# A change to a kernel

A Trainium2 kernel in raw Bass. Each change is traced through the code before it is run; then its result is given, and at the end why.

## The inputs

From the reference program:

~~~python
D_MODEL = 1024
BATCH = 1
SEQ = 256
DEPTH = 4
DEC_BATCH = 1
DEC_SEQ = 32
PAST_LEN = 512
CHUNK = 64
N_MIXERS = 3
N_POOL_LAYERS = (DEPTH + 2) // 3
N_ATTN_LAYERS = (DEPTH + 1) // 3
N_RWKV_LAYERS = DEPTH // 3
D_FF = 4 * D_MODEL
RMS_EPS = 1e-6
POOL_WINDOWS = (2, 4, 8, 16)
POOL_GROUPS = 4
POOL_GW = D_MODEL // POOL_GROUPS
POOL_HIST = max(POOL_WINDOWS) - 1
ATTN_HEADS = 8
ATTN_HEAD_DIM = D_MODEL // ATTN_HEADS
IDX_HEADS = 8
IDX_DIM = 64
TOPK_MAX = 256
ROPE_THETA = 500000.0
ROPE_FRACTION = 4
Q_BLOCK = 128
NEG_INF = -1e30
Q_W = ATTN_HEADS * ATTN_HEAD_DIM
OFF_K = Q_W
OFF_V = OFF_K + ATTN_HEAD_DIM
OFF_QI = OFF_V + ATTN_HEAD_DIM
OFF_KI = OFF_QI + IDX_HEADS * IDX_DIM
OFF_WI = OFF_KI + IDX_DIM
ATTN_IN_W = OFF_WI + IDX_HEADS
RWKV_HEAD = 64
RWKV_HEADS = D_MODEL // RWKV_HEAD
DECAY_LORA = 64
AAA_LORA = 64
GATE_LORA = 128
LNX_EPS = 64e-5
kernel_name = 'hybrid_pool_dsa_rwkv7_stream_step'
~~~

The reference program's inputs, by name, type and shape:

~~~text
x_prompt: float32 [1, 256, 1024]
x_sample: float32 [1, 32, 1024]
state_pool: float32 [2, 1, 15, 1024]
cache_k: float32 [1, 1, 512, 128]
cache_v: float32 [1, 1, 512, 128]
cache_kidx: float32 [1, 1, 512, 64]
state_shift: float32 [1, 1, 1, 1024]
state_wkv: float32 [1, 1, 16, 64, 64]
ln1_g: float32 [4, 1024]
ln2_g: float32 [4, 1024]
w_up: float32 [4, 1024, 4096]
w_down: float32 [4, 4096, 1024]
ln_f_g: float32 [1024]
pool_w: float32 [2, 4, 256, 256]
pool_scale: float32 [2, 1024]
attn_w_in: float32 [1, 1024, 1864]
attn_w_out: float32 [1, 1024, 1024]
rwkv_mix: float32 [1, 6, 1024]
rwkv_w0: float32 [1, 1024]
rwkv_w1: float32 [1, 1024, 64]
rwkv_w2: float32 [1, 64, 1024]
rwkv_a0: float32 [1, 1024]
rwkv_a1: float32 [1, 1024, 64]
rwkv_a2: float32 [1, 64, 1024]
rwkv_g1: float32 [1, 1024, 128]
rwkv_g2: float32 [1, 128, 1024]
rwkv_k_k: float32 [1, 1024]
rwkv_k_a: float32 [1, 1024]
rwkv_r_k: float32 [1, 16, 64]
rwkv_w_r: float32 [1, 1024, 1024]
rwkv_w_k: float32 [1, 1024, 1024]
rwkv_w_v: float32 [1, 1024, 1024]
rwkv_w_o: float32 [1, 1024, 1024]
rwkv_lnx_g: float32 [1, 1024]
rwkv_lnx_b: float32 [1, 1024]
~~~

## The kernel

This version passes the check below. Parts that the changes do not touch are left out, as marked.

~~~python
import concourse.bass as bass
from concourse import mybir
import numpy as np
F32, F32R = mybir.dt.float32, mybir.dt.float32r
ALU, ACT, AX = mybir.AluOpType, mybir.ActivationFunctionType, mybir.AxisListType
P = 128
D = 1024
C = D // P
SEQ, DEC = 256, 32
T = SEQ + DEC
PAST = 512
DEPTH = 4
FF = 4 * D
KT = 4
CW = 512
RAWS, SPLITS = 4, 2
# ... lines 17 to 29 left out
THETA = 500000.0
N = 64
CH = 32
NCH = T // CH
HEADS16 = D // N
KW = N + CH
# ... lines 36 to 47 left out
def shape_constants():
    pos = np.concatenate([np.arange(SEQ), PAST + np.arange(DEC)]).astype(np.float32)
    parts = {}
# ... lines 51 to 54 left out
    def rope(dim, block):
        half = dim // 4 // 2
        inv = np.float32(THETA) ** (-np.arange(half, dtype=np.float32) / np.float32(half))
# ... lines 58 to 68 left out
    parts["cos_i"], parts["sin_i"], parts["swap_i"] = rope(DI, DI)
    count = np.arange(HIST) + 1.0
# ... lines 71 to 77 stand in the diff
    parts["from_head"] = np.zeros((P, D))
    parts["from_head"][0:D // N] = to_head.transpose(1, 0, 2).reshape(D // N, D)
# ... lines 80 to 83 left out
    order, at = {}, 0
    for k, v in parts.items():
        order[k] = (at, v.shape[1])
        at += v.shape[1]
    return np.concatenate([v for v in parts.values()], axis=1).astype(np.float32), order
class Signal:
    def __init__(self, nc, name):
        self.sem, self.base = nc.alloc_semaphore(name), 0
    def at(self, k):
        return self.base + k
# ... lines 94 to 97 left out
        self.sem, self.n = nc.alloc_semaphore(name), 0
    def step(self, eng, ins):
        self.n += 1
        ins.then_inc(self.sem, 1)
        eng.wait_ge(self.sem, self.n)
def build(nc, A, O, const_order):
# ... lines 104 to 107 left out
    hi_at = raw_at + RAWS * KT * CW * 4
    lo_at = hi_at + SPLITS * KT * CW * 4
    work = lo_at + SPLITS * KT * CW * 4
    def at(name, offset, shape, dt=F32):
        return nc.alloc_sbuf_tensor_at(name, shape, dt, offset=offset)
    def unit(k):
        return work + k * UNIT
# ... lines 115 to 117 left out
        def take(self, name, shape, dt=F32):
            size = int(np.prod(shape[1:])) * 4
            t = at(name, self.next, shape, dt)
            self.next += (size + 31) // 32 * 32
            return t
# ... lines 123 to 128 left out
    ident, ones, head_ones = (fixed[:, k * P:(k + 1) * P] for k in range(3))
# ... lines 130 to 137 left out
    PS = nc.alloc_psum_tensor("PS", [P, 8, 512], F32)
# ... lines 139 to 141 left out
    consts = A["shape_constants"]
    def const_dram(name, rows=P):
        o, w = const_order[name]
        return consts[0:rows, o:o + w]
# ... lines 146 to 149 left out
    S = {n: Signal(nc, n) for n in (
# ... lines 151 to 153 left out
        "max_ready", "exp_ready", "prob_ready", "turned", "turned_out", "value_ready", "value_out", "taken",
        "repeated", "residual", "added", "pre_hi", "pre_lo", "lerp_ready", "in_hi",
# ... lines 156 to 162 stand in the diff
        return w[r0:r0 + KT * P, c0:c0 + width].rearrange("(k p) n -> p k n", p=P)
    chunks = []
# ... lines 165 to 167 left out
        for c0 in range(0, cols, CW):
# ... lines 169 to 215 left out
    def make_lo(dve, n, repeat=0, early=False):
        if n in split_early["lo"] or n >= len(chunks):
            return
        if early:
            split_early["lo"].add(n)
        width = chunks[n][1]
        dve.wait_ge(hi_made, n + 1)
        if repeat:
            nc.vector.tensor_tensor(w_lo[:, n % SPLITS, :, width:width + repeat],
                                    raw[:, n % RAWS, :, width - repeat:width],
                                    w_hi[:, n % SPLITS, :, width:width + repeat].bitcast(F32), ALU.subtract)
        nc.vector.tensor_tensor(w_lo[:, n % SPLITS, :, 0:width], raw[:, n % RAWS, :, 0:width],
                                w_hi[:, n % SPLITS, :, 0:width].bitcast(F32), ALU.subtract).then_inc(lo_made, 1)
    def use_chunk(slot, rhs_hi, rhs_lo, bank, first, last, width=CW, midway=None):
# ... lines 230 to 258 left out
    def norm_pe(pe, sq, bank=7):
# ... lines 260 to 263 left out
    def norm_dve(dve, gain, row, outs, bank=7):
# ... lines 265 to 282 left out
    after = dict(zip(STAGES, STAGES[1:]))
# ... lines 284 to 355 left out
        make_hi(act, end, early=True)
# ... lines 357 to 364 left out
        make_lo(dve, end, early=True)
# ... lines 366 to 374 left out
        load, pe_s, dve_s = S["stage_load"], S["stage_pe"], S["stage_dve"]
# ... lines 376 to 396 left out
                            .then_inc(S["load2"].sem, 16)
# ... lines 398 to 407 left out
                pe.wait_ge(S["load2"].sem, S["load2"].at(16 * (len(VEC_SOURCES) + 1)))
# ... lines 409 to 547 left out
    def project_residual(stage, key, src=None, halves=None, before=None, ready=None):
        a = first_chunk[key]
        act_s, dve_s = S["act2"], S["dve2"]
        with nc.Block() as block:
# ... lines 552 to 557 stand in the diff
                    before["act"](act)
                for k in () if halves else (0, KT):
# ... lines 560 to 592 left out
        squares_s, sum_s, inv_s, root_s, h_s, turned, tok_act, tok_dve, store = (S[n] for n in (
            "squares", "sum_ready", "var_ready", "rstd_ready", "h_ready", "turned", "act2", "dve2", "store"))
        parts = ((0, 2, P), (2, 3, DEC))
# ... lines 596 to 663 left out
        load, pe_s, dve_s, act_s, pool_s = (S[k] for k in ("stage_load", "stage_pe", "stage_dve", "stage_act",
                                                           "stage_pool"))
        in_hi, in_lo = S["in_hi"], S["in_lo"]
# ... lines 667 to 758 left out
                    sp.dma_start(O[2 + g][j, 0], rows[0:HIST, g, :]).then_inc(S["store"].sem, 16)
                sp.wait_ge(S["store"].sem, S["store"].at(32))
# ... lines 761 to 817 left out
        load, pe_s, dve_s, act_s, pool_s = (S[k] for k in ("stage_load", "stage_pe", "stage_dve", "stage_act",
                                                           "stage_pool"))
# ... lines 820 to 964 left out
                        .then_inc(S["store"].sem, 16)
                    sp.dma_start(O[5 + 2 * k][0, 0], tok[0:DEC, 2, :]).then_inc(S["store"].sem, 16)
# ... lines 967 to 1181 left out
                sp.wait_ge(S["store"].sem, S["store"].at(0))
    def stage_rwkv():
        a0 = first_chunk["rwkv_w_r"]
        load, pe_s, dve_s, act_s, pool_s = (S[k] for k in ("stage_load", "stage_pe", "stage_dve", "stage_act",
                                                           "stage_pool"))
# ... lines 1187 to 1190 left out
        bk = at("bk", unit(4), [P, 2, C, T])
# ... lines 1192 to 1197 left out
        ar = at("ar", unit(12), [P, 2, C, T])
# ... lines 1199 to 1212 left out
        HN = D // N
        to_head = at("to_head", unit(9) + 8192, [P, C, HN])
        g2 = at("gate_w2", hi_at, [P, D])
        inner = at("lora_inner", unit(14), [P, 3, T])
        last_decay = at("last_decay", unit(14) + 3456, [P, C, NCH])
        LAST = (SEQ, HS - 1)
        parts = ((1, 0, SEQ), (SEQ + 2, SEQ, DEC))
        lerp_s, in_hi, in_lo = S["lerp_ready"], S["in_hi"], S["in_lo"]
# ... lines 1221 to 1234 left out
                    sp.dma_start(dst[0:N, :], A[name][0]).then_inc(S["load2"].sem, 16)
                sp.dma_start(scan_keep[:, :], const_dram("scan_keep")).then_inc(S["load2"].sem, 16)
                sp.dma_start(to_head[:, :, :].rearrange("p c n -> p (c n)"), const_dram("to_head")) \
                    .then_inc(S["load2"].sem, 16)
# ... lines 1239 to 1241 left out
                        .then_inc(S["store"].sem, 16)
                load_ahead(sp, a0 + 5, a0 + 12)
                sp.wait_ge(S["store"].sem, S["store"].at(32))
# ... lines 1245 to 1279 left out
                        pe.wait_ge(S["load2"].sem, S["load2"].at(64))
# ... lines 1281 to 1480 left out
                def step(ins):
                    dve_own.step(dve, ins)
# ... lines 1483 to 1514 left out
        GT = 4 * CH
        PSLOTS, SSLOTS = SEQ // GT * HEADS16, HEADS16 // 4
        small_at = unit(14)
        v_tok, a_tok = at("v_tokens", hi_at, [P, PSLOTS, N]), at("a_tokens", hi_at + 8192, [P, PSLOTS, N])
        k_tok = at("k_tokens", hi_at + 16384, [P, PSLOTS, KW])
        b_tok = at("b_tokens", hi_at + 28672, [P, PSLOTS, KW])
        gram = at("gram", hi_at + 40960, [P, 2, PSLOTS, CH])
        inv = at("inverse", hi_at + 49152, [P, CH, CH])
        product = [at(f"product{i}", hi_at + 53248 + 1024 * i, [P, 256]) for i in range(2)]
        tail = Area(hi_at + 55296)
# ... lines 1525 to 1543 stand in the diff
        state_at.update({"s0": unit(7) + 6144, "s1": unit(10) + 16384})
# ... lines 1545 to 1553 stand in the diff
        def group(g):
            return slice(CH * g, CH * g + CH)
        tok_jobs = [(src, dst, g) for src, dst in ((v[:, :, :], v_tok), (ar[:, 0, :, :], a_tok), (t2[:, :, :], k_tok),
                                                   (t1[:, :, :], b_tok)) for g in range(2)]
        with nc.Block() as block:
# ... lines 1559 to 1565 stand in the diff
                sp.wait_ge(load.sem, load.at(48))
            @block.tensor
# ... lines 1568 to 1602 left out
            def _(dve):
# ... lines 1604 to 1610 stand in the diff
        act_s.close(5)
        dve_s.close(5)
        pool_s.close(1)
        (gram_a, gram_bc, gram_smp, masked_a, masked_bc, masked_smp, zeroed, inverted, spread_ak, based, applied, solved_out,
         applied_k, k_solved, carry_pe, carried, adds_pe, adds_out, y_own_out, step_pe, stepped, y_pe, y_out, rows_pe,
         rows_out, out_pe, out_made) = (S[n] for n in (
# ... lines 1617 to 1625 stand in the diff
            def slot(ng, half, c):
                return HEADS16 * ng + C * half + c
            @block.tensor
            def _(pe):
# ... lines 1630 to 1638 left out
                def gram_out(ng):
                    for c in range(C):
                        for g in range(4):
                            t = slice((4 * ng + g) * CH, (4 * ng + g + 1) * CH)
                            for kind in range(2):
                                for half in range(2):
                                    at0 = c * N + kind * CH
# ... lines 1646 to 1648 left out
                    mm.then_inc(gram_bc.sem, 1)
                def gram_sample():
                    t = slice(SEQ, T)
# ... lines 1652 to 1657 stand in the diff
                            f, c, at0 = half_of(h % 2), h // 2, h // 4 * P + N + kind * CH
                            mm = nc.tensor.matmul(PS[group(h % 4), 0, at0:at0 + CH], bk[f, kind, c, t], ar[f, 1, c, t],
                                                  start=True, stop=True)
                    mm.then_inc(gram_smp.sem, 1)
                def apply(diag, rhs, b, sig):
                    for s in range(8 * b, 8 * b + 8):
                        mm = nc.tensor.matmul(PS[:, 2 * b + s % 8 // 4, s % 4 * KW:(s % 4 + 1) * KW], diag[:, s, :],
                                              rhs[:, s, :], start=True, stop=True)
                    mm.then_inc(sig.sem, 1)
                def apply_sample(diag, rhs, bank, sig):
                    for s in range(SSLOTS):
                        mm = nc.tensor.matmul(PS[:, bank, s * KW:(s + 1) * KW], diag[:, s, :], rhs[:, s, :],
                                              start=True, stop=True)
                    mm.then_inc(sig.sem, 1)
                def carries(ng, q):
# ... lines 1673 to 1679 left out
                    mm.then_inc(carry_pe.sem, 1)
                def adds(ng, q):
# ... lines 1682 to 1694 left out
                    mm.then_inc(adds_pe.sem, 1)
                def sample_products(lhs, rhs, bank, at0, width):
                    for h in range(HEADS16):
                        col = at0 + h // 4 * width
# ... lines 1699 to 1743 stand in the diff
                    else:
                        pe.wait_ge(carried.sem, carried.at(i))
                    carries(ng, q)
                    if i:
                        pe.wait_ge(adds_out.sem, adds_out.at(i))
                        pe.wait_ge(y_own_out.sem, y_own_out.at(i))
                    adds(ng, q)
# ... lines 1751 to 1797 stand in the diff
            def _(pool):
                nc.gpsimd.memset(ak_diag[:, :, :], 0.0).then_inc(zeroed.sem, 1)
                nc.gpsimd.memset(x_diag[:, :, :], 0.0).then_inc(zeroed.sem, 1)
            @block.scalar
            def _(act):
                act.wait_ge(zeroed.sem, zeroed.at(1))
                act.wait_ge(masked_a.sem, masked_a.at(2))
                for g in range(4):
                    ins = nc.scalar.activation(ak_diag[group(g), :, group(g)], gram[group(g), 1, :, :], ACT.Copy)
# ... lines 1807 to 1814 stand in the diff
                                         PS[:, 2 * b:2 * b + 2, 0:4 * KW], ACT.Copy).then_inc(solved_out.sem, 1)
                banks = PS[:, 4:8, :]
                for i, (ng, q) in enumerate(quads()):
                    act.wait_ge(adds_pe.sem, adds_pe.at(i + 1))
                    nc.scalar.activation(add[:, 4 * ng:4 * ng + 4, 4 * q:4 * q + 4, :],
                                         banks[:, :, 0:4 * N].rearrange("p g (c n) -> p g c n", n=N), ACT.Copy) \
                        .then_inc(adds_out.sem, 1)
                    nc.scalar.activation(y[:, 4 * q:4 * q + 4, ng * GT:(ng + 1) * GT].rearrange("p c (g t) -> p g c t", t=CH),
# ... lines 1823 to 1835 stand in the diff
                nc.scalar.activation(y[:, :, SEQ:T].rearrange("p (i b) t -> p b i t", b=2),
                                     pair[:, :, 4 * N:4 * KW].rearrange("p b (i t) -> p b i t", t=CH), ACT.Copy) \
                    .then_inc(y_own_out.sem, 1)
                act.wait_ge(y_pe.sem, y_pe.at(2))
                for n in range(w_out, w_out + 2):
                    make_hi(act, n, early=True)
                for g in range(2):
                    act.wait_ge(out_pe.sem, out_pe.at(g + 1))
                    nc.scalar.activation(state_out[0:N, g, :].rearrange("p (b n) -> p b n", b=2),
# ... lines 1845 to 1851 stand in the diff
                sp.dma_start(from_head[0:HN, :, :].rearrange("p c n -> p (c n)"), const_dram("from_head", HN)) \
                    .then_inc(S["load2"].sem, 16)
                for g in range(2):
# ... lines 1855 to 1861 stand in the diff
                def step(ins):
                    dve_own.step(dve, ins)
                def substitute(x, first, end):
                    flat = x[:, :, :]
                    for s in range(first, end):
                        rows, cols = s, CH - 1 - s
                        tmp = product[s % 2][:, 0:rows * cols].rearrange("p (j t) -> p j t", t=cols)
                        step(V.tensor_tensor(tmp, flat[:, 0:s, s:s + 1].to_broadcast([P, rows, cols]),
                                             flat[:, s, s + 1:CH].unsqueeze(1).to_broadcast([P, rows, cols]), ALU.mult))
                        step(V.tensor_tensor(flat[:, 0:s, s + 1:CH], flat[:, 0:s, s + 1:CH], tmp, ALU.add))
                def diagonal(x):
                    step(V.memset(x[:, :, :].rearrange("p s t -> p (s t)")[:, 0:CH * CH:CH + 1], 1.0))
                for ng in range(2):
                    dve.wait_ge(gram_a.sem, gram_a.at(ng + 1))
                    V.tensor_tensor(gram[:, :, HEADS16 * ng:HEADS16 * (ng + 1), :],
                                    PS[:, 2 * ng:2 * ng + 2, :].rearrange("p b (s k n) -> p k (b s) n", k=2, n=CH),
# ... lines 1878 to 1884 stand in the diff
                        V.tensor_tensor(dst[:, HEADS16 * ng:HEADS16 * (ng + 1), N:KW],
                                        PS[:, 4 + 2 * ng:6 + 2 * ng, :].rearrange("p b (s k n) -> p k (b s) n", k=2, n=CH)
# ... lines 1887 to 1995 stand in the diff
            for q in range(2):
# ... lines 1997 to 2005 left out
            pe.wait_ge(S["load2"].sem, S["load2"].at(16))
            for q in range(2):
                for c in range(KT * q, KT * q + KT):
                    mm = nc.tensor.matmul(PS[:, c, 0:T], from_head[0:HN, c, :], var[0:HN, :], start=True, stop=True)
                mm.then_inc(spread_s.sem, 1)
# ... lines 2011 to 2013 left out
            ins.then_inc(S["gain_ready"].sem, 1)
# ... lines 2015 to 2022 left out
        def norm_heads_dve(dve):
# ... lines 2024 to 2033 left out
            V.reciprocal(var[0:HN, :], var[0:HN, :]).then_inc(inv_s_.sem, 1)
            dve.wait_ge(S["gain_ready"].sem, S["gain_ready"].at(1))
# ... lines 2036 to 2038 left out
            for q in range(2):
                dve.wait_ge(spread_s.sem, spread_s.at(q + 1))
                dve_own.step(dve, V.tensor_tensor(y[:, four(q), :], y[:, four(q), :], PS[:, four(q), 0:T], ALU.mult))
                V.tensor_tensor(y[:, four(q), :], y[:, four(q), :], bonus[:, four(q), :], ALU.add).then_inc(mixed_s.sem, 1)
# ... lines 2043 to 2052 stand in the diff
        key = stage.rstrip("0123")
        STAGE[key](*([int(stage[len(key):])] if key in ("mlp", "pool") else []))
# ... lines 2055 to 2066 left out
    constants, order = shape_constants()
# ... lines 2068 to 2077 left out
~~~

## The check

Each version is built for the chip and then run in the instruction-level simulator with its race detector on. The run must end, and the outputs must be finite and agree with the reference within bounds. A version can fail by a data race, a semaphore race, a deadlock, NaN or inf, wrong values, a read of memory that it has not written, or a refusal by the build. The simulator fills memory that was never written with NaN and refuses most reads of bytes that still belong to an earlier tile.

## Change 1, to the kernel above

~~~diff
--- before.py
+++ after.py
@@ -71,7 +71,7 @@
     parts["inv_count"] = np.broadcast_to(1.0 / count, (P, HIST))
     parts["scan_keep"] = np.broadcast_to((np.arange(T) % CH != 0) * 1.0, (P, T))
     t, s = np.arange(P)[:, None] % CH, np.arange(CH)[None, :]
-    parts["chunk_masks"] = np.concatenate([(s < t) * 1.0, (t <= s) * 1.0], axis=1)
+    parts["chunk_masks"] = np.concatenate([(s < t) * 1.0, (t <= s) * 1.0, (t < s) * 1.0], axis=1)
     parts["pair_eye"] = (np.arange(P)[:, None] % N == np.arange(N)[None, :]) * 1.0
     to_head = np.arange(D // N)[None, :, None] == 2 * np.arange(C)[:, None, None] + head_of[None, None, :]
     parts["to_head"] = to_head.transpose(2, 0, 1).reshape(P, D // N * C) * 1.0
@@ -156,7 +156,8 @@
         "in_lo", "y_copied", "mean_ready", "centred", "centred_sq", "spread_ready", "spread_inv", "root_ready",
         "mixed_ready", "gram_a", "gram_bc", "gram_smp", "masked_a", "masked_bc", "masked_smp", "zeroed", "inverted",
         "spread_ak", "based", "applied", "solved_out", "applied_k", "k_solved", "carry_pe", "carried", "adds_pe",
-        "adds_out", "y_own_out", "step_pe", "stepped", "y_pe", "y_out", "rows_pe", "rows_out", "out_pe", "out_made", "gain_ready",
+        "adds_out", "y_own_out", "step_pe", "stepped", "y_pe", "y_out", "rows_pe", "rows_out", "out_pe", "out_made", "gain_ready", "spread_x", "x_copied",
+        "power_pe", "power_out", "double_pe", "double_out", "deviation",
         "inner_done", "inner_out", "lora_done", "lora_out", "proj_out")}
     dve_own, act_own, pool_own = Own(nc, "dve_own"), Own(nc, "act_own"), Own(nc, "pool_own")
     def rows4(w, r0, c0, width=CW):
@@ -552,6 +553,8 @@
             @block.sync
             def _(sp):
                 load_ahead(sp, a, a + 4)
+                if before:
+                    before["sp"](sp)
             @block.scalar
             def _(act):
                 if before:
@@ -1525,19 +1528,17 @@
         va_s = tail.take("va_sample", [P, 2, SSLOTS, N])
         bk_s = tail.take("bk_sample", [P, 2, SSLOTS, KW])
         gram_s = tail.take("gram_sample", [P, 2, SSLOTS, CH])
-        inv_s = tail.take("inverse_sample", [P, CH, CH])
-        x_diag_s = tail.take("x_diag_sample", [P, SSLOTS, P])
+        gram_t = tail.take("gram_turned", [P, SSLOTS, CH])
         ak_diag_s = tail.take("ak_diag_sample", [P, SSLOTS, P])
+        power = [tail.take("power0", [P, 2, SSLOTS, P]), at("power1", unit(12) + 4096, [P, 2, SSLOTS, P])]
         x_diag = at("x_diag", unit(10), [P, PSLOTS, P])
         ak_diag = at("ak_diag", unit(6), [P, PSLOTS, P])
         solved = at("solved", unit(4), [P, PSLOTS, KW])
-        solved_s = at("solved_sample", unit(4) + 12288, [P, SSLOTS, KW])
         state_rows = at("state_rows", unit(4) + 13824, [P, HEADS16, N])
-        inv_back = at("inverse_back", unit(12) + 4096, [P, CH, CH])
         carry = at("carry", hi_at + 28672, [P, 8, C, KW])
-        carry_s = at("carry_sample", hi_at + 55296 + 5120, [P, C, KW])
+        carry_s = at("carry_sample", hi_at + 55296 + 8704, [P, C, KW])
         add = at("add", unit(10), [P, 8, C, N])
-        add_s = at("add_sample", hi_at + 55296 + 5120 + 3072, [P, C, N])
+        add_s = at("add_sample", hi_at + 55296 + 8704 + 3072, [P, C, N])
         y = at("y", unit(6), ARC)
         state_at = {n: unit(12) + 2048 * (n - 2) for n in range(2, 6)}
         state_at.update({n: unit(7) + 2048 * (n - 6) for n in range(6, 9)})
@@ -1545,9 +1546,9 @@
         states = {n: at(f"state_{n}", a, [P, C, N]) for n, a in state_at.items()}
         states[1] = add[:, 0, :, :]
         state_out = at("state_out", unit(4), [P, 2, D])
-        masks = at("masks", small_at, [P, 2, CH])
-        pair_eye = at("pair_eye", small_at + 256, [P, N])
-        to_head = at("to_head_again", small_at + 512, [P, C, HN])
+        masks = at("masks", small_at, [P, 3, CH])
+        pair_eye = at("pair_eye", small_at + 384, [P, N])
+        to_head = at("to_head_again", small_at + 640, [P, C, HN])
         from_head = at("from_head_again", unit(4) + 8192, [P, C, P])
         def half_of(i):
             return slice(N * i, N * i + N)
@@ -1559,7 +1560,7 @@
             @block.sync
             def _(sp):
                 sp.dma_start(masks[:, :, :].rearrange("p a b -> p (a b)"),
-                             consts[:, const_order["chunk_masks"][0]:const_order["chunk_masks"][0] + 2 * CH]) \
+                             const_dram("chunk_masks")) \
                     .then_inc(load.sem, 16)
                 sp.dma_start(pair_eye[:, :], const_dram("pair_eye")).then_inc(load.sem, 16)
                 sp.dma_start(to_head[:, :, :].rearrange("p c n -> p (c n)"), const_dram("to_head")).then_inc(load.sem, 16)
@@ -1604,7 +1605,7 @@
                 copy_out(dve, 1, dve_s)
             @block.gpsimd
             def _(pool):
-                nc.gpsimd.memset(x_diag_s[:, :, :], 0.0)
+                nc.gpsimd.memset(power[0][:, :, :, :], 0.0)
                 nc.gpsimd.memset(ak_diag_s[:, :, :], 0.0).then_inc(pool_s.sem, 1)
         load.close(48)
         pe_s.close(10)
@@ -1617,9 +1618,12 @@
             "gram_a", "gram_bc", "gram_smp", "masked_a", "masked_bc", "masked_smp", "zeroed", "inverted", "spread_ak",
             "based", "applied", "solved_out", "applied_k", "k_solved", "carry_pe", "carried", "adds_pe", "adds_out",
             "y_own_out", "step_pe", "stepped", "y_pe", "y_out", "rows_pe", "rows_out", "out_pe", "out_made"))
+        spread_x, x_copied, power_pe, power_out, double_pe, double_out = (S[n] for n in (
+            "spread_x", "x_copied", "power_pe", "power_out", "double_pe", "double_out"))
         strict = masks[:, 0, :].unsqueeze(1).unsqueeze(1)
         upto = masks[:, 1, :].unsqueeze(1).unsqueeze(1)
         w_out = first_chunk["rwkv_w_o"]
+        CHAIN = (1, 2, 3, 8, 4, 5, 6, 7)
         with nc.Block() as block:
             def quads():
                 return [(ng, q) for ng in range(2) for q in range(2)]
@@ -1652,6 +1656,10 @@
                     for h in range(HEADS16):
                         f, c, at0 = half_of(h % 2), h // 2, h // 4 * P
                         nc.tensor.matmul(PS[group(h % 4), 0, at0:at0 + N], ar[f, 0, c, t], bk[f, :, c, t],
+                                         start=True, stop=True)
+                    for h in range(HEADS16):
+                        f, c, at0 = half_of(h % 2), h // 2, h // 4 * CH
+                        nc.tensor.matmul(PS[group(h % 4), 1, at0:at0 + CH], bk[f, 0, c, t], ar[f, 0, c, t],
                                          start=True, stop=True)
                     for kind in range(2):
                         for h in range(HEADS16):
@@ -1699,45 +1707,68 @@
                         mm = nc.tensor.matmul(PS[half_of(h % 2), bank + h // 2 % 2, col:col + width],
                                               lhs(group(h % 4), h // 4), rhs(group(h % 4), h // 4), start=True, stop=True)
                     return mm
-                def step(n, bank):
+                def doubling(level):
+                    now = power[level % 2]
+                    if level:
+                        pe.wait_ge(power_out.sem, power_out.at(level))
+                    if level < 4:
+                        for kind in range(2 if level < 3 else 1):
+                            for s in range(SSLOTS):
+                                mm = nc.tensor.matmul(PS[:, 1 + kind, s * P:(s + 1) * P], now[:, 1 - kind, s, :],
+                                                      now[:, kind, s, :], start=True, stop=True)
+                        mm.then_inc(power_pe.sem, 1)
+                    if level:
+                        pe.wait_ge(double_out.sem, double_out.at(level))
+                    for s in range(SSLOTS):
+                        out = PS[:, 3, s * KW:(s + 1) * KW]
+                        nc.tensor.matmul(out, now[:, 0, s, :], bk_s[:, 0, s, :], start=True, stop=False)
+                        mm = nc.tensor.matmul(out, ident, bk_s[:, 0, s, :], start=False, stop=True)
+                    mm.then_inc(double_pe.sem, 1)
+                def step(j):
+                    n = CHAIN[j]
                     for q in range(2):
-                        if n != 8:
-                            if n > 1:
-                                pe.wait_ge(stepped.sem, stepped.at(2 * (n - 2) + q + 1))
+                        if j:
+                            pe.wait_ge(stepped.sem, stepped.at(2 * (j - 1) + q + 1))
                         for c in range(4 * q, 4 * q + 4):
                             for half in range(2):
                                 f = half_of(half)
                                 w = carry[f, n, c, 0:N] if n != 8 else carry_s[f, c, 0:N]
-                                mm = nc.tensor.matmul(PS[f, bank + q, c % 4 * N:(c % 4 + 1) * N], w,
+                                mm = nc.tensor.matmul(PS[f, 4 + q, c % 4 * N:(c % 4 + 1) * N], w,
                                                       (states[n] if n != 8 else states["s0"])[f, c, :],
                                                       start=True, stop=True)
                         mm.then_inc(step_pe.sem, 1)
-                def outputs(n):
+                def outputs(j):
+                    n = CHAIN[j]
                     for c in range(C):
                         for half in range(2):
                             f = half_of(half)
                             w = carry[f, n, c, N:KW] if n != 8 else carry_s[f, c, N:KW]
-                            at0 = n % 2 * 256 + c * CH
-                            mm = nc.tensor.matmul(PS[f, n // 2, at0:at0 + CH],
+                            bank, at0 = (n // 2, n % 2 * 256 + c * CH) if n != 8 else (6, c * CH)
+                            mm = nc.tensor.matmul(PS[f, bank, at0:at0 + CH],
                                                   (states[n] if n != 8 else states["s0"])[f, c, :], w,
                                                   start=True, stop=True)
                     if n % 2 or n == 8:
                         mm.then_inc(y_pe.sem, 1)
                 gram_pair(0)
                 gram_pair(1)
+                pe.wait_ge(masked_a.sem, masked_a.at(1))
+                gram_sample()
                 gram_out(0)
                 gram_out(1)
-                pe.wait_ge(masked_a.sem, masked_a.at(1))
-                gram_sample()
-                pe.wait_ge(inverted.sem, inverted.at(1))
-                for b in range(4):
-                    if b == 0:
-                        pe.wait_ge(masked_smp.sem, masked_smp.at(1))
-                    apply(x_diag, b_tok, b, applied)
-                pe.wait_ge(spread_ak.sem, spread_ak.at(1))
+                pe.wait_ge(masked_smp.sem, masked_smp.at(1))
+                pe.wait_ge(spread_ak.sem, spread_ak.at(2))
+                for level in range(5):
+                    doubling(level)
+                pe.wait_ge(x_copied.sem, x_copied.at(1))
+                pe.wait_ge(spread_x.sem, spread_x.at(1))
+                pe.wait_ge(double_out.sem, double_out.at(5))
+                apply(x_diag, b_tok, 0, applied)
+                apply(x_diag, b_tok, 1, applied)
                 for b in range(4):
                     pe.wait_ge(solved_out.sem, solved_out.at(b + 1))
                     apply(ak_diag, solved, b, applied_k)
+                    if b < 2:
+                        apply(x_diag, b_tok, b + 2, applied)
                 for i, (ng, q) in enumerate(quads()):
                     if i == 0:
                         pe.wait_ge(k_solved.sem, k_solved.at(4))
@@ -1751,47 +1782,38 @@
                 pe.wait_ge(carried.sem, carried.at(4))
                 pe.wait_ge(adds_out.sem, adds_out.at(4))
                 pe.wait_ge(y_own_out.sem, y_own_out.at(4))
+                pe.wait_ge(load.sem, load.at(16))
                 for c in range(C):
-                    if c == 0:
-                        pe.wait_ge(load.sem, load.at(16))
-                    mm = nc.tensor.transpose(PS[:, 3, c * N:(c + 1) * N],
+                    mm = nc.tensor.transpose(PS[:, 6, c * N:(c + 1) * N],
                                              state_rows[0:N, 2 * c:2 * c + 2, :].rearrange("v h k -> v (h k)"),
                                              ident[0:N, 0:N])
                 mm.then_inc(rows_pe.sem, 1)
-                pe.wait_ge(inverted.sem, inverted.at(2))
-                apply_sample(x_diag_s, bk_s[:, 0, :, :], 7, applied)
+                apply_sample(ak_diag_s, bk_s[:, 0, :, :], 7, applied_k)
+                step(0)
+                outputs(0)
+                pe.wait_ge(k_solved.sem, k_solved.at(5))
                 pe.wait_ge(rows_out.sem, rows_out.at(1))
-                step(1, 5)
+                sample_products(lambda g, s: va_s[g, 1, s, :], lambda g, s: bk_s[g, 0, s, :], 6, 0, KW) \
+                    .then_inc(carry_pe.sem, 1)
+                step(1)
                 outputs(1)
-                pe.wait_ge(spread_ak.sem, spread_ak.at(2))
-                pe.wait_ge(solved_out.sem, solved_out.at(5))
-                apply_sample(ak_diag_s, solved_s, 7, applied_k)
-                step(2, 5)
+                pe.wait_ge(carried.sem, carried.at(5))
+                sample_products(lambda g, s: bk_s[g, 1, s, 0:N], lambda g, s: va_s[g, 0, s, :], 6, 0, N)
+                sample_products(lambda g, s: va_s[g, 0, s, :], lambda g, s: bk_s[g, 1, s, N:KW], 6, 4 * N, CH) \
+                    .then_inc(adds_pe.sem, 1)
+                step(2)
                 outputs(2)
-                pe.wait_ge(k_solved.sem, k_solved.at(5))
-                sample_products(lambda g, s: va_s[g, 1, s, :], lambda g, s: solved_s[g, s, :], 3, 0, KW) \
-                    .then_inc(carry_pe.sem, 1)
-                step(3, 5)
-                outputs(3)
-                pe.wait_ge(carried.sem, carried.at(5))
-                sample_products(lambda g, s: bk_s[g, 1, s, 0:N], lambda g, s: va_s[g, 0, s, :], 3, 0, N)
-                sample_products(lambda g, s: va_s[g, 0, s, :], lambda g, s: bk_s[g, 1, s, N:KW], 3, 4 * N, CH) \
-                    .then_inc(adds_pe.sem, 1)
-                for n in range(4, 8):
-                    step(n, 5)
-                    if n == 6:
-                        pe.wait_ge(adds_out.sem, adds_out.at(5))
-                        pe.wait_ge(y_own_out.sem, y_own_out.at(5))
-                    outputs(n)
-                pe.wait_ge(stepped.sem, stepped.at(14))
-                step(8, 5)
-                outputs(8)
+                pe.wait_ge(adds_out.sem, adds_out.at(5))
+                pe.wait_ge(y_own_out.sem, y_own_out.at(5))
+                for j in range(3, 8):
+                    step(j)
+                    outputs(j)
                 for g in range(2):
-                    pe.wait_ge(stepped.sem, stepped.at(14 + 2 * g))
-                    if g == 0:
-                        pe.wait_ge(y_out.sem, y_out.at(4))
+                    pe.wait_ge(stepped.sem, stepped.at(16))
+                    if g:
+                        pe.wait_ge(y_out.sem, y_out.at(3))
                     for c in range(C):
-                        mm = nc.tensor.transpose(PS[0:N, 2 * g + c // 4, c % 4 * P:(c % 4 + 1) * P],
+                        mm = nc.tensor.transpose(PS[0:N, 4 + 2 * g + c // 4, c % 4 * P:(c % 4 + 1) * P],
                                                  states[(8, "s1")[g]][:, c, :], ident)
                     mm.then_inc(out_pe.sem, 1)
             @block.gpsimd
@@ -1807,8 +1829,26 @@
                 ins.then_inc(spread_ak.sem, 1)
                 act.wait_ge(masked_smp.sem, masked_smp.at(1))
                 for g in range(4):
+                    nc.scalar.activation(power[0][group(g), 0, :, group(g)], gram_s[group(g), 0, :, :], ACT.Copy)
+                    nc.scalar.activation(power[0][group(g), 1, :, group(g)], gram_t[group(g), :, :], ACT.Copy)
                     ins = nc.scalar.activation(ak_diag_s[group(g), :, group(g)], gram_s[group(g), 1, :, :], ACT.Copy)
                 ins.then_inc(spread_ak.sem, 1)
+                for level in range(5):
+                    if level < 4:
+                        kinds = 2 if level < 3 else 1
+                        act.wait_ge(power_pe.sem, power_pe.at(level + 1))
+                        if level:
+                            act.wait_ge(double_pe.sem, double_pe.at(level))
+                        nc.scalar.activation(power[(level + 1) % 2][:, 0:kinds, :, :].rearrange("p k s n -> p k (s n)"),
+                                             PS[:, 1:1 + kinds, :], ACT.Copy).then_inc(power_out.sem, 1)
+                    act.wait_ge(double_pe.sem, double_pe.at(level + 1))
+                    nc.scalar.activation(bk_s[:, 0, :, :], PS[:, 3, 0:4 * KW].rearrange("p (s n) -> p s n", n=KW), ACT.Copy) \
+                        .then_inc(double_out.sem, 1)
+                act.wait_ge(inverted.sem, inverted.at(1))
+                act.wait_ge(zeroed.sem, zeroed.at(2))
+                for g in range(2):
+                    ins = nc.scalar.activation(x_diag[group(g), :, group(g)], gram[group(g), 0, :, :], ACT.Copy)
+                ins.then_inc(spread_x.sem, 1)
                 for b in range(4):
                     act.wait_ge(applied.sem, applied.at(b + 1))
                     nc.scalar.activation(solved[:, 8 * b:8 * b + 8, :].rearrange("p (b s) n -> p b (s n)", b=2),
@@ -1823,13 +1863,10 @@
                                          banks[:, :, 4 * N:4 * KW].rearrange("p g (c t) -> p g c t", t=CH), ACT.Copy) \
                         .then_inc(y_own_out.sem, 1)
                 act.wait_ge(rows_pe.sem, rows_pe.at(1))
-                nc.scalar.activation(states["s0"][:, :, :], PS[:, 3, :].rearrange("p (c n) -> p c n", n=N), ACT.Copy) \
+                nc.scalar.activation(states["s0"][:, :, :], PS[:, 6, :].rearrange("p (c n) -> p c n", n=N), ACT.Copy) \
                     .then_inc(rows_out.sem, 1)
-                act.wait_ge(applied.sem, applied.at(5))
-                nc.scalar.activation(solved_s[:, :, :], PS[:, 7, 0:4 * KW].rearrange("p (s n) -> p s n", n=KW), ACT.Copy) \
-                    .then_inc(solved_out.sem, 1)
                 act.wait_ge(adds_pe.sem, adds_pe.at(5))
-                pair = PS[:, 3:5, :]
+                pair = PS[:, 6:8, :]
                 nc.scalar.activation(add_s[:, :, :].rearrange("p (i b) n -> p b i n", b=2),
                                      pair[:, :, 0:4 * N].rearrange("p b (i n) -> p b i n", n=N), ACT.Copy) \
                     .then_inc(adds_out.sem, 1)
@@ -1845,7 +1882,7 @@
                                          PS[0:N, 2 * g:2 * g + 2, :], ACT.Copy).then_inc(out_made.sem, 1)
             @block.sync
             def _(sp):
-                sp.wait_ge(gram_smp.sem, gram_smp.at(1))
+                sp.wait_ge(gram_bc.sem, gram_bc.at(2))
                 sp.dma_start(state_rows[0:N, :, :], A["state_wkv"][0, 0].rearrange("h v k -> v h k")) \
                     .then_inc(load.sem, 16)
                 sp.wait_ge(y_pe.sem, y_pe.at(1))
@@ -1855,7 +1892,6 @@
                     sp.wait_ge(out_made.sem, out_made.at(g + 1))
                     sp.dma_start(O[12 + g][0, 0].rearrange("h v k -> v h k"),
                                  state_out[0:N, g, :].rearrange("v (h k) -> v h k", k=N)).then_inc(S["store"].sem, 16)
-                sp.wait_ge(S["store"].sem, S["store"].at(32))
             @block.vector
             def _(dve):
                 V = nc.vector
@@ -1878,7 +1914,16 @@
                                     strict.to_broadcast([P, 2, HEADS16, CH]), ALU.mult).then_inc(masked_a.sem, 1)
                 dve.wait_ge(masked_a.sem, masked_a.at(2))
                 step(V.transpose(inv[:, :, :], gram[:, 0, :, :].rearrange("p s n -> p n s")))
-                substitute(inv, 1, 16)
+                substitute(inv, 1, 8)
+                dve.wait_ge(gram_smp.sem, gram_smp.at(1))
+                grams_s = PS[:, 0, :].rearrange("p (s k n) -> p k s n", k=4, n=CH)
+                V.tensor_tensor(gram_s[:, :, :, :], grams_s[:, 0:2, :, :], strict.to_broadcast([P, 2, SSLOTS, CH]),
+                                ALU.mult)
+                V.tensor_tensor(gram_t[:, :, :], PS[:, 1, 0:SSLOTS * CH].rearrange("p (s n) -> p s n", n=CH),
+                                masks[:, 2, :].unsqueeze(1).to_broadcast([P, SSLOTS, CH]), ALU.mult)
+                V.tensor_tensor(bk_s[:, :, :, N:KW], grams_s[:, 2:4, :, :], upto.to_broadcast([P, 2, SSLOTS, CH]),
+                                ALU.mult).then_inc(masked_smp.sem, 1)
+                substitute(inv, 8, 22)
                 for ng in range(2):
                     dve.wait_ge(gram_bc.sem, gram_bc.at(ng + 1))
                     for kind, dst in enumerate((b_tok, k_tok)):
@@ -1887,109 +1932,105 @@
                                         [:, kind, :, :],
                                         masks[:, 1, :].unsqueeze(1).to_broadcast([P, HEADS16, CH]), ALU.mult) \
                             .then_inc(masked_bc.sem, 1)
-                dve.wait_ge(gram_smp.sem, gram_smp.at(1))
-                grams_s = PS[:, 0, :].rearrange("p (s k n) -> p k s n", k=4, n=CH)
-                step(V.tensor_tensor(gram_s[:, :, :, :], grams_s[:, 0:2, :, :], strict.to_broadcast([P, 2, SSLOTS, CH]),
-                                     ALU.mult))
-                V.tensor_tensor(bk_s[:, :, :, N:KW], grams_s[:, 2:4, :, :], upto.to_broadcast([P, 2, SSLOTS, CH]),
-                                ALU.mult).then_inc(masked_smp.sem, 1)
-                substitute(inv, 16, CH - 1)
+                substitute(inv, 22, CH - 1)
                 diagonal(inv)
+                V.transpose(gram[:, 0, :, :].rearrange("p s n -> p n s"), inv[:, :, :]).then_inc(inverted.sem, 1)
+                dve.wait_ge(inverted.sem, inverted.at(1))
                 dve.wait_ge(zeroed.sem, zeroed.at(2))
-                for g in range(4):
-                    ins = V.transpose(x_diag[group(g), :, group(g)].rearrange("p s n -> p n s"), inv[group(g), :, :])
-                ins.then_inc(inverted.sem, 1)
-                pad = gram[:, 0, PSLOTS - (CH - SSLOTS):PSLOTS, :]
-                dve.wait_ge(masked_smp.sem, masked_smp.at(1))
-                step(V.tensor_copy(inv_back[:, 0:SSLOTS, :], gram_s[:, 0, :, :]))
-                step(V.tensor_copy(inv_back[:, SSLOTS:CH, :], pad))
-                step(V.transpose(inv_s[:, :, :], inv_back[:, :, :].rearrange("p s n -> p n s")))
-                substitute(inv_s, 1, 8)
+                for g in range(2, 4):
+                    ins = V.tensor_copy(x_diag[group(g), :, group(g)], gram[group(g), 0, :, :])
+                ins.then_inc(x_copied.sem, 1)
+                def decays(ng, q):
+                    n4, c4 = slice(4 * ng, 4 * ng + 4), slice(4 * q, 4 * q + 4)
+                    V.tensor_tensor(carry[:, n4, c4, 0:N],
+                                    pair_eye[:, :].unsqueeze(1).unsqueeze(1).to_broadcast([P, 4, 4, N]),
+                                    last_decay[:, c4, n4].rearrange("p c n -> p n c").unsqueeze(3)
+                                    .to_broadcast([P, 4, 4, N]), ALU.mult).then_inc(based.sem, 1)
+                dve.wait_ge(spread_x.sem, spread_x.at(1))
+                dve.wait_ge(spread_ak.sem, spread_ak.at(1))
+                decays(1, 0)
+                decays(1, 1)
+                dve.wait_ge(double_out.sem, double_out.at(5))
+                V.tensor_tensor(carry_s[:, :, 0:N], pair_eye[:, :].unsqueeze(1).to_broadcast([P, C, N]),
+                                last_decay[:, :, 8:9].to_broadcast([P, C, N]), ALU.mult).then_inc(based.sem, 1)
                 for b in range(4):
                     dve.wait_ge(applied_k.sem, applied_k.at(b + 1))
                     out = k_tok[:, 8 * b:8 * b + 8, :].rearrange("p (b s) n -> p b (s n)", b=2)
                     V.tensor_tensor(out, out, PS[:, 2 * b:2 * b + 2, 0:4 * KW], ALU.add).then_inc(k_solved.sem, 1)
-                substitute(inv_s, 8, 13)
+                    if b == 1:
+                        dve.wait_ge(applied.sem, applied.at(4))
+                        decays(0, 0)
+                    if b == 2:
+                        decays(0, 1)
                 banks = PS[:, 0:4, 0:4 * KW].rearrange("p g (c n) -> p g c n", n=KW)
-                def decay_of(n0, n1, c0, c1):
-                    return last_decay[:, c0:c1, n0:n1].rearrange("p c n -> p n c")
+                dve.wait_ge(based.sem, based.at(5))
                 for i, (ng, q) in enumerate(quads()):
                     c4 = slice(4 * q, 4 * q + 4)
                     n4 = slice(4 * ng, 4 * ng + 4)
-                    step(V.tensor_tensor(carry[:, n4, c4, 0:N],
-                                         pair_eye[:, :].unsqueeze(1).unsqueeze(1).to_broadcast([P, 4, 4, N]),
-                                         decay_of(4 * ng, 4 * ng + 4, 4 * q, 4 * q + 4).unsqueeze(3)
-                                         .to_broadcast([P, 4, 4, N]), ALU.mult))
                     dve.wait_ge(carry_pe.sem, carry_pe.at(i + 1))
                     V.tensor_tensor(carry[:, n4, c4, 0:N], carry[:, n4, c4, 0:N], banks[:, :, :, 0:N], ALU.add)
                     V.tensor_tensor(carry[:, n4, c4, N:KW],
                                     ar[:, 1, c4, ng * GT:(ng + 1) * GT].rearrange("p c (g t) -> p g c t", t=CH),
                                     banks[:, :, :, N:KW], ALU.add).then_inc(carried.sem, 1)
-                    substitute(inv_s, *((13, 17), (17, 21), (21, 26), (26, 31))[i])
-                diagonal(inv_s)
-                step(V.transpose(inv_back[:, :, :].rearrange("p s n -> p n s"), inv_s[:, :, :]))
-                for g in range(4):
-                    ins = V.tensor_copy(x_diag_s[group(g), :, group(g)], inv_back[group(g), 0:SSLOTS, :])
-                ins.then_inc(inverted.sem, 1)
-                step(V.tensor_tensor(carry_s[:, :, 0:N], pair_eye[:, :].unsqueeze(1).to_broadcast([P, C, N]),
-                                     last_decay[:, :, 8:9].to_broadcast([P, C, N]), ALU.mult))
-                def advance(n, bank, dst, extra):
+                def advance(j):
+                    n = CHAIN[j]
+                    dst, extra = (states[n + 1], add[:, n, :, :]) if n != 8 else (states["s1"], add_s)
                     for q in range(2):
                         c4 = slice(4 * q, 4 * q + 4)
-                        dve.wait_ge(step_pe.sem, step_pe.at(2 * (n - 1) + q + 1))
+                        dve.wait_ge(step_pe.sem, step_pe.at(2 * j + q + 1))
                         V.tensor_tensor(dst[:, c4, :], extra[:, c4, :],
-                                        PS[:, bank + q, 0:4 * N].rearrange("p (c n) -> p c n", n=N), ALU.add) \
+                                        PS[:, 4 + q, 0:4 * N].rearrange("p (c n) -> p c n", n=N), ALU.add) \
                             .then_inc(stepped.sem, 1)
-                def finish(bank):
-                    n0 = 2 * bank
-                    dve.wait_ge(y_pe.sem, y_pe.at(bank + 1))
-                    if bank == 4:
-                        out, ps = y[:, :, SEQ:T], PS[:, 4, 0:256].rearrange("p (c t) -> p c t", t=CH)
-                    elif bank == 0:
+                def finish(order, n):
+                    dve.wait_ge(y_pe.sem, y_pe.at(order + 1))
+                    if n == 8:
+                        out, ps = y[:, :, SEQ:T], PS[:, 6, 0:256].rearrange("p (c t) -> p c t", t=CH)
+                    elif n == 0:
                         out, ps = y[:, :, CH:2 * CH], PS[:, 0, 256:512].rearrange("p (c t) -> p c t", t=CH)
                     else:
-                        out = y[:, :, n0 * CH:(n0 + 2) * CH].rearrange("p c (n t) -> p n c t", t=CH)
-                        ps = PS[:, bank, :].rearrange("p (n c t) -> p n c t", n=2, t=CH)
+                        out = y[:, :, n * CH:(n + 2) * CH].rearrange("p c (n t) -> p n c t", t=CH)
+                        ps = PS[:, n // 2, :].rearrange("p (n c t) -> p n c t", n=2, t=CH)
                     V.tensor_tensor(out, out, ps, ALU.add).then_inc(y_out.sem, 1)
                 dve.wait_ge(adds_out.sem, adds_out.at(4))
                 dve.wait_ge(y_own_out.sem, y_own_out.at(4))
-                advance(1, 5, states[2], add[:, 1, :, :])
-                finish(0)
-                advance(2, 5, states[3], add[:, 2, :, :])
                 dve.wait_ge(applied_k.sem, applied_k.at(5))
                 V.tensor_tensor(bk_s[:, 1, :, :], bk_s[:, 1, :, :], PS[:, 7, 0:4 * KW].rearrange("p (s n) -> p s n", n=KW),
                                 ALU.add).then_inc(k_solved.sem, 1)
+                advance(0)
+                finish(0, 0)
                 dve.wait_ge(carry_pe.sem, carry_pe.at(5))
-                pair = PS[:, 3:5, 0:4 * KW].rearrange("p b (i n) -> p b i n", n=KW)
+                pair = PS[:, 6:8, 0:4 * KW].rearrange("p b (i n) -> p b i n", n=KW)
                 V.tensor_tensor(carry_s[:, :, 0:N].rearrange("p (i b) n -> p b i n", b=2),
                                 carry_s[:, :, 0:N].rearrange("p (i b) n -> p b i n", b=2), pair[:, :, :, 0:N], ALU.add)
                 V.tensor_tensor(carry_s[:, :, N:KW].rearrange("p (i b) n -> p b i n", b=2),
                                 ar[:, 1, :, SEQ:T].rearrange("p (i b) n -> p b i n", b=2), pair[:, :, :, N:KW], ALU.add) \
                     .then_inc(carried.sem, 1)
-                advance(3, 5, states[4], add[:, 3, :, :])
-                finish(1)
-                for n in range(4, 8):
-                    advance(n, 5, states[n + 1], add[:, n, :, :])
-                    if n % 2:
-                        finish(n // 2)
-                    if n >= 6:
-                        make_lo(dve, w_out + n - 6, early=True)
+                advance(1)
+                advance(2)
+                finish(1, 2)
                 dve.wait_ge(adds_out.sem, adds_out.at(5))
                 dve.wait_ge(y_own_out.sem, y_own_out.at(5))
-                advance(8, 5, states["s1"], add_s)
-                finish(4)
+                advance(3)
+                finish(2, 8)
+                for j in range(4, 8):
+                    advance(j)
+                    if j % 2:
+                        finish((j + 1) // 2, CHAIN[j] - 1)
+                    if j >= 6:
+                        make_lo(dve, w_out + j - 6, early=True)
         load.close(16)
         for sig, n in ((gram_a, 2), (gram_bc, 2), (gram_smp, 1), (masked_a, 2), (masked_bc, 4), (masked_smp, 1),
-                       (zeroed, 2), (inverted, 2), (spread_ak, 2), (applied, 5), (solved_out, 5), (applied_k, 5),
+                       (zeroed, 2), (inverted, 1), (spread_ak, 2), (spread_x, 1), (x_copied, 1), (based, 5), (power_pe, 4),
+                       (power_out, 4), (double_pe, 5), (double_out, 5), (applied, 4), (solved_out, 4), (applied_k, 5),
                        (k_solved, 5), (carry_pe, 5), (carried, 5), (adds_pe, 5), (adds_out, 5), (y_own_out, 5),
                        (step_pe, 16), (stepped, 16), (y_pe, 5), (y_out, 5), (rows_pe, 1), (rows_out, 1),
-                       (out_pe, 2), (out_made, 2), (S["store"], 32)):
+                       (out_pe, 2), (out_made, 2)):
             sig.close(n)
         ysq = at("y_squared", unit(10), ARC)
         gain = at("gate_gain", unit(11), ARC)
         mean_s, centred, squared_s, spread_s, inv_s_, root_s, mixed_s, deviation_s = (S[n] for n in (
             "mean_ready", "centred", "centred_sq", "spread_ready", "spread_inv", "root_ready", "mixed_ready",
-            "based"))
+            "deviation"))
         def four(q):
             return slice(KT * q, KT * q + KT)
         def norm_heads_pe(pe):
@@ -2043,10 +2084,12 @@
                 dve.wait_ge(in_hi.sem, in_hi.at(q + 1))
                 V.tensor_tensor(x_lo[:, four(q), :], y[:, four(q), :], x_hi[:, four(q), :].bitcast(F32), ALU.subtract) \
                     .then_inc(in_lo.sem, 1)
-        before = {"act": norm_heads_act, "dve": norm_heads_dve, "pe": norm_heads_pe}
+        def states_stored(sp):
+            sp.wait_ge(S["store"].sem, S["store"].at(32))
+        before = {"sp": states_stored, "act": norm_heads_act, "dve": norm_heads_dve, "pe": norm_heads_pe}
         project_residual("rwkv", "rwkv_w_o", halves=(x_hi, x_lo), before=before, ready=in_lo)
         for sig, n in ((mean_s, 2), (centred, 2), (squared_s, 2), (deviation_s, 1), (inv_s_, 1), (root_s, 1),
-                       (spread_s, 2), (mixed_s, 2), (in_hi, 2), (in_lo, 2), (S["load2"], 16), (S["gain_ready"], 1)):
+                       (spread_s, 2), (mixed_s, 2), (in_hi, 2), (in_lo, 2), (S["load2"], 16), (S["store"], 32), (S["gain_ready"], 1)):
             sig.close(n)
     STAGE = {"input": stage_input, "mlp": stage_mlp, "output": stage_output, "pool": stage_pool, "attn": stage_attn, "rwkv": stage_rwkv}
     for stage in STAGES:
~~~

### Trace

1. The hunks, in order.
- `chunk_masks` gains a third block, `t < s`.
- New signals: `spread_x`, `x_copied`, `power_pe/out`, `double_pe/out`, `deviation`.
- `project_residual` calls `before["sp"]`.
- Sample buffers: `inv_s`, `x_diag_s`, `solved_s` and `inv_back` go; `gram_t` and `power` come; `carry_s` and `add_s` move.
- Masks become 3 wide; `pair_eye` and `to_head` shift.
- The pool memset targets `power[0]`.
- PE: a transposed sample gram in bank 1, `doubling`, chain order `CHAIN`, samples in banks 6 and 7, final transposes in banks 4 to 7.
- ACT: power and doubling copies, half of the `x_diag` spread, `s0` from bank 6, sample copies from 6:8.
- SP: `state_rows` waits on `gram_bc`; the store wait moves to the next block.
- DVE: new mask, inverse, decay and advance order.
- Closing counts follow; `deviation_s` gets its own signal.

2. Space in the tail, from hi_at+55296: `va_s` 0..2048, `bk_s` ..5120, `gram_s` ..6144, `gram_t` ..6656, `ak_diag_s` ..8704, `power0` ..12800. `carry_s` takes 8704..11776 and `add_s` 11776..13824. The old tail reached 14336, so nothing grows past it. `carry_s` lies on `power0`: DVE writes it after `double_out.at(5)`, and ACT raises that only after PE's level 4, the last reader of `power[0]`. The masks take 3*32*4 = 384 bytes, `pair_eye` 384..640, `to_head` from 640: disjoint.

3. Does `power1`, at unit(12)+4096, hit live data? It lies in `ar[:, 0]`. ACT's first write waits `power_pe.at(1)`, behind all PE grams in order. The Trainium skill's TensorE page says matmuls complete in program order. States 4 and 5 reuse the bytes only after `step_pe`, far behind level 3. Closed.

4. The sample gram moves before `gram_out`. It writes banks 0 and 1; `masked_a.at(1)` releases exactly `PS[:, 0:2]`. In bank 1, head h writes quadrant h%4 from row tile 64*(h%2), so one quadrant never sees two row tiles. Doubling then writes banks 1, 2 and 3: PE waits `masked_smp`, which DVE raises after both `masked_a` reads and the `gram_t` read.

5. Doubling by hand. Level 0: kind 0 is `now[1].T @ now[0]` = A², kind 1 is the square of the transpose; `power_pe`=1, then `double_pe`=1 for (I + A.T)b. ACT writes `power[1]`, giving `power_out`=1, then `bk_s[:, 0]`, giving `double_out`=1. Level 2: PE waits `power_out` 2 and `double_out` 2; ACT overwrites `power[1]` after `power_pe` 3 and `double_pe` 2, so level 1's reads have ended. Level 3 makes only A^16 in `power[0]`; level 4 uses it. Totals are 4, 4, 5, 5, matching `close`. Each slot's `start=True` is followed directly by its own accumulation, so another slot's clearing of the bank's bits harms nothing. Powers 1, 2, 4, 8, 16 cover a nilpotent 32x32 block, and the orientation agrees with `apply`.

6. The main inverse is transposed back into `gram[:, 0]`, then copied by ACT for groups 0, 1 and by DVE for 2, 3, both after `zeroed.at(2)`. PE waits `x_copied` and `spread_x`. `decays(1, *)` writes carry n 4..7, hi_at+40960..53248, over `gram` and `inv`: `spread_ak` and `spread_x` end ACT's reads, DVE's own precede. `decays(0, *)` writes over `b_tok` after `applied.at(4)`. PE reaches that count in its b=1 trip, without needing any later `k_solved`. No cycle.

7. Banks in the applies: x b=0 uses 0,1; x b=1 uses 2,3; ak b=0 reuses 0,1 after `solved_out` 1; x b=2 uses 4,5; ak b=1 uses 2,3; x b=3 uses 6,7. DVE's `masked_bc` reads of 4..7 precede `x_copied`. Clean.

8. The sample path. Transposes write bank 6 and `apply_sample` bank 7, after `y_own_out.at(4)`. The carry product into 6 and 7 waits `k_solved` 5 and `rows_out` 1. The adds wait `carried` 5. `outputs(3)`, n=8, writes bank 6 after `adds_out` 5 and `y_own_out` 5. DVE raises `k_solved` 5 before `advance(0)`, which PE can meet.

9. Chain: `step(0)` uses state 1; `step(3)` uses `s0` and waits `stepped` 5 and 6; `step(4)` uses `states[4]`, made by `advance(2)`, and waits 7 and 8; `step(7)` waits 13 and 14. `y_pe` rises for n = 1, 3, 8, 5, 7; `finish` is called as (0,0), (1,2), (2,8), (3,4), (4,6), the same order.

10. The final states: who reads the new banks? PE now writes `PS[0:N, 4 + 2 * g + c // 4, ...]`: g=0 into banks 4,5; g=1 into 6,7. PE's waits, `stepped.at(16)` and `y_out.at(3)`, protect those banks. ACT's copy into `state_out[0:N, g, :]` has the source `PS[0:N, 2 * g:2 * g + 2, :]`. That line is context in the last ACT hunk, so it is unchanged: g=0 reads banks 0,1; g=1 reads 2,3. The old PE line wrote `2 * g + c // 4`, which matched; now the two differ.

11. What do banks 0..3 hold then? Bank 0 columns 256..511 hold `outputs` for n=1, its lower columns the earlier carry product; bank 1 holds n=2 and 3, bank 2 n=4 and 5, bank 3 n=6 and 7. All are written and finite, so there is no NaN and no unwritten read. `O[12]` and `O[13]` receive these products in place of the turned states, on every schedule.

12. Is that stray read also a race? PE's writes to banks 0..3 precede `out_pe`, so write against read is ordered. DVE's `finish(4, 6)` reads bank 3 after `stepped` 16, with no order against ACT's g=1 read of bank 3. The Trainium skill's PSUM page counts read against read from two engines as a collision. In time, ACT's g=1 read comes behind 16 transposes and the 1024-element g=0 copy, while DVE's 512-element `finish` starts near `stepped` 16, so overlap is unlikely. By their bytes, two reads are no data race in memory; by that page's bank rule this unordered pair can still collide.

13. The store wait moves into the next block's SP, after `load_ahead`. The `state_out` bytes stay under DMA meanwhile; whether that block writes unit(4) early depends on left-out lines, so it does not decide.

14. Weighing: the certain fault is step 10, two state outputs copied from banks that hold token outputs. The late store wait is only possible. Wrong values in the stored RWKV states are expected, with the run itself ending normally.

Verdict before the run: it gives wrong values (chance of passing: 4 in 100).

### Result

The version failed with a data race.

~~~text
RaceCondition: Single-core race (core 0)
WRITE(carry_6484) without proper synchronization with prior op READ(gram_6469) which is DVE instruction #620, but this WRITE is only synchronized with DVE instructions through #619.
Prior Instruction I-8283 : DVE TensorCopy wait:S[zeroed]>=2 out=[dt.float32@x_diag_6480_set+262208:[[4096, 32], [128, 32], [1, 32]]] in=[dt.float32@gram_6469_set+131072:[[2048, 32], [1, 1024]]] 
Current Instruction I-8287 : DVE TensorTensor wait:S[spread_ak]>=1 out=[dt.float32@carry_6484_set+3072:[[6144, 128], [768, 4], [96, 4], [1, 64]]] in=[dt.float32@pair_eye_6500_set:[[64, 128], [0, 4], [0, 4], [1, 64]], dt.float32@last_decay_5284_set+4:[[72, 128], [1, 4], [9, 4], [0, 64]]] op=AluOpType.mult  update:S[based]++1
~~~

## Trying a fix

The WRITE is `decays(1, 0)`: its output offset 3072 is 4 * 768, so n = 4. Its bytes at hi_at+40960 are those of `gram`. The READ, #620, is the new `V.tensor_copy` at g=2, since 131072 is 64 * 2048. Step 6 let program order settle this, but one engine's queue does not. The `inverted` wait reaches only #619, the transpose; `spread_x` and `spread_ak` end ACT's reads. The copies raise `x_copied` on g=3, and DVE never waits for it. A wait there, before `decays`, covers both copies and lets the early decays stay.

The other DVE overlays printed have a wait between. Step 10's mismatch is real too: the final transposes fill banks 4 to 7 and ACT copies 0 to 3; its source must follow.

~~~diff
--- before.py
+++ after.py
@@ -1880,5 +1880,5 @@
                     act.wait_ge(out_pe.sem, out_pe.at(g + 1))
                     nc.scalar.activation(state_out[0:N, g, :].rearrange("p (b n) -> p b n", b=2),
-                                         PS[0:N, 2 * g:2 * g + 2, :], ACT.Copy).then_inc(out_made.sem, 1)
+                                         PS[0:N, 4 + 2 * g:6 + 2 * g, :], ACT.Copy).then_inc(out_made.sem, 1)
             @block.sync
             def _(sp):
@@ -1947,4 +1947,5 @@
                                     last_decay[:, c4, n4].rearrange("p c n -> p n c").unsqueeze(3)
                                     .to_broadcast([P, 4, 4, N]), ALU.mult).then_inc(based.sem, 1)
+                dve.wait_ge(x_copied.sem, x_copied.at(1))
                 dve.wait_ge(spread_x.sem, spread_x.at(1))
                 dve.wait_ge(spread_ak.sem, spread_ak.at(1))
~~~

`x_copied` reaches 1 when the g=3 copy ends, and the g=2 copy ends before it, so `decays` no longer meets a pending read. The wait needs nothing from another engine, and the closing count stays 1. ACT then copies the banks that PE filled, so the state outputs should be right, and its read of bank 3 beside `finish` goes. What remains open is the late store wait, which rests on left-out lines that likely spare `state_out`. Chance of passing: 83 in 100.

The patched version passed the check.

The run confirms that the check passes with both edits; it tested neither hunk alone, and the patched version was not run on a chip. The patch cures: the wait orders both copies before `decays(1, 0)`, and ACT now reads the banks that PE fills. By the model of held instructions given below, the wait only satisfies the checker; the bank edit mends the fault that a chip would meet. The late store wait, for which the forecast guessed at left-out lines, raised no report.

## Why change 1 failed

The rule comes from the message: to the race detector, queue order on DVE is not synchronization, so within a block an overlay needs a wait or an explicit drain that covers the engine's own last read.

On the chip, the VectorE page's model of held instructions covers the race. The g = 3 copy starts at partition 96, the `decays` operands at partition 0, so the write is held until every earlier Vector instruction has finished. By that model, which no vendor document describes, only the checker objects to this order. Not run.

The trace in hindsight. Step 6 went wrong in the last clause of this sentence: "`spread_ak` and `spread_x` end ACT's reads, DVE's own precede." It had the overlap and settled DVE's own reads by program order, citing no page for that. In the earlier kernel the carry decays were written through `step(...)`, after other `step` calls such as `step(V.tensor_copy(inv_back[:, 0:SSLOTS, :], gram_s[:, 0, :, :]))`, so waits on `dve_own` came between.

Steps 10 and 11 name a second, real fault by the code. The race was reported first, so the wrong values were never seen in a run. Step 14's forecast of "the run itself ending normally" was false: the run stopped on the race.

To carry over. When a buffer is laid over bytes that DVE has just read in the same block, name the semaphore wait or the explicit drain that covers the last of those reads; program order on DVE does not satisfy this race detector, even where the VectorE page's model would hold the instruction.
